# A change to a kernel

A Trainium2 kernel in raw Bass. Each change is traced through the code before it is run; then its result is given, and at the end why.

## The inputs

From the reference program:

~~~python
D_MODEL = 1024
BATCH = 1
SEQ = 256
DEPTH = 2
N_MIXERS = 2
N_A = (DEPTH + 1) // 2
N_B = DEPTH // 2
LRU_WIDTH = D_MODEL
N_LRU_BLOCKS = 4
LRU_BLOCK = LRU_WIDTH // N_LRU_BLOCKS
CONV_WIDTH = 4
LRU_C = 8.0
A_MIN = 0.9
A_MAX = 0.999
HEAD_DIM = 64
N_HEADS = D_MODEL // HEAD_DIM
Q_BLOCK = 128
D_FF = int(math.ceil(8 * D_MODEL / 3 / 256)) * 256
RMS_EPS = 1e-6
DEPTH_2 = 1
MOBA_HEADS = 8
MOBA_HEAD_DIM = 64
MOBA_WIDTH = MOBA_HEADS * MOBA_HEAD_DIM
MOBA_BLOCK = 256
MOBA_TOPK = 3
MOBA_QCHUNK = 128
HGRN_HEADS = 4
HGRN_KDIM = 128
HGRN_VDIM = 128
HGRN_WIDTH = HGRN_HEADS * HGRN_VDIM
HGRN_CHUNK = 64
LOG_DECAY_MASK = -1e4
EXP_CLIP = 30.0
REL_BUCKETS = 32
REL_MAX_DIST = 2048
PLE_DIM = 256
NEG_INF = -1e30
IN_COLS = (MOBA_WIDTH,) * 4 + (HGRN_HEADS * HGRN_KDIM,) * 2 + (HGRN_WIDTH,) * 2 + (D_MODEL,) * 2
IN_WIDTH = sum(IN_COLS)
_drawn_inputs = setup_inputs
def setup_inputs(seed=0):
    out = dict(first_inputs(seed))
    for name, value in second_inputs(seed + 1).items():
        if name != "x":
            out[name + "_2"] = value
    return out
def setup_inputs(seed=0):
    import zlib
    import numpy as np
    out = dict(_drawn_inputs(seed))
    spreads = {}
    factors = {'lru_gate_b': 8.0,
     'q_norm_gain_2': 8.0,
     'k_norm_gain_2': 8.0,
     'hgrn_out_gain_2': 4.085,
     'rel_bias_2': 5.824}
    for name, (base, spread) in spreads.items():
        noise = np.random.default_rng([zlib.crc32(name.encode()), seed]).standard_normal(out[name].shape)
        drawn = base * np.exp(spread * noise) if base else spread * noise
        out[name] = jnp.asarray(drawn.astype(out[name].dtype))
    for name, factor in factors.items():
        out[name] = (out[name] * factor).astype(out[name].dtype)
    return out
~~~

## The kernel

This version passes the check below. Parts that the changes do not touch are left out, as marked.

~~~python
from contextlib import ExitStack
import concourse.bass as bass
from concourse import mybir
F32 = mybir.dt.float32
F32R = mybir.dt.float32r
U32 = mybir.dt.uint32
ALU = mybir.AluOpType
ACT = mybir.ActivationFunctionType
P = 128
S = 256
D = 1024
DT = D // P
# ... lines 13 to 17 left out
RING = 4
AHEAD = 3
# ... lines 20 to 25 left out
GROUPS = 4
HGRN_HEADS = 4
HEAD_ORDER = (1, 2, 3, 0)
LEVELS = (0, 64, 32, 16, 8, 4, 2, 1, 128)
STAGES = {}
_c = _b = 0
for _name, _n, _banks in (
    ("rec_a", 3, 1), ("gates_a", 1, 4), ("rec_b", 1, 1), ("branch_a", 1, 1), ("gates_b", 1, 4),
# ... lines 34 to 38 left out
    STAGES[_name] = (_c, _n, _b)
# ... lines 40 to 42 left out
ROWS_A = (("mix_norm", 16), ("ffn_norm", 16), ("final_norm", 8), ("b_in", 16), ("conv_w", 32),
# ... lines 44 to 53 left out
CONST = {}
_r = 0
for _name, _n in (("ident", 128), ("mean_d", 128), ("anti", 128), ("suffix", 128), ("neg", 128),
                  ("mean_head", 128), ("mean_v", 128), ("causal", 384), ("levels", 8 * 128),
                  ("bucket", 384)):
    CONST[_name] = _r
    _r += _n
N_CONST = _r
# ... lines 62 to 64 left out
def build(nc, t, out):
    ctx = ExitStack()
    with ctx:
        def sb(name, shape, dt=F32):
            return ctx.enter_context(nc.sbuf_tensor(name, shape, dt))
        def sem(name):
# ... lines 71 to 74 left out
        const = sb("const", [P, N_CONST])
# ... lines 76 to 87 left out
        def over(name, kb, shape, dt=F32):
            return nc.alloc_sbuf_tensor_at("a_" + name, shape, dt, offset=base + int(kb * 1024))
# ... lines 90 to 103 left out
        p_tok = over("p_tok", 74, [P, 2, S])
        phi = over("phi", 76, [P, 2, S], F32R)
        plo = over("plo", 78, [P, 2, S], F32R)
        ghi = over("ghi", 0, [P, FFN_PAIRS, PAIR], F32R)
        glo = over("glo", 22, [P, FFN_PAIRS, PAIR], F32R)
        tg = over("tg", 44, [P, 2, PAIR])
        sg = over("sg", 48, [P, 2, PAIR])
        tu = over("tu", 70, [P, 2, PAIR])
        qa = over("qa", 0, [P, 2, 2, S])
        ka = over("ka", 4, [P, 2, 2, S])
# ... lines 114 to 120 stand in the diff
        fb = over("fb", 0, [P, 2, PAIR])
        score = over("score", 0, [P, HGRN_HEADS * 2, P])
        qb = over("qb", 4, [P, 2, PAIR])
        kb = over("kb", 8, [P, 2, PAIR])
        cum = over("cum", 12, [P, 1024])
        vb = over("vb", 16, [P, 2, 512])
        cross = over("cross", 20, [P, HGRN_HEADS, P])
        mq = over("mq", 22, [P, 4, S])
        mk = over("mk", 26, [P, 4, S])
        mv = over("mv", 30, [P, 2, 512])
# ... lines 131 to 154 left out
        bank = [ctx.enter_context(nc.psum_tensor(f"bank{n}", [P, PAIR], F32)) for n in range(8)]
        bias_dram = nc.dram_tensor("bias_scratch", (8, 384), F32, kind="Internal").ap()
        def cst(name, n=128):
            return const[:, CONST[name]:CONST[name] + n]
        ident = cst("ident")
# ... lines 160 to 168 left out
        s_x = [sem(f"x_in{n}") for n in range(2)]
        s_ident, s_gain, s_par, s_const, s_p, s_relb = map(
            sem, ("ident_in", "gain_in", "par_in", "const_in", "p_in", "relb_in"))
        raw_full = [sem(f"raw_full{n}") for n in range(RAWS)]
        hi_done, lo_dve, lo_pool = map(sem, ("hi_done", "lo_dve", "lo_pool"))
        chunk_done = sem("chunk_done")
        banks_read = sem("banks_read")
        gain_t, gain_done, par_t, par_done, relb_pad, bkt_t, bkt_done, bkt_out, bias_in, p_t, p_hi, p_lo = map(
            sem, ("gain_t", "gain_done", "par_t", "par_done", "relb_pad", "bkt_t", "bkt_done", "bkt_out", "bias_in", "p_t", "p_hi",
                  "p_lo"))
        xg_ready, x_hi, x_lo, sq_ready, ss_acc, ss_done, mean_ready, sd_ready, rs_ready = map(
            sem, ("xg_ready", "x_hi", "x_lo", "sq_ready", "ss_acc", "ss_done", "mean_ready",
                  "sd_ready", "rs_ready"))
        ms_ready = sem("ms_ready")
        rst_ready, rst_read = map(sem, ("rst_ready", "rst_read"))
        sp_abs, tap_ready, rc_ready, rc_hi, rc_lo, br_z, br_sq, br_cube, br_in, br_tanh = map(
            sem, ("sp_abs", "tap_ready", "rc_ready", "rc_hi", "rc_lo", "br_z", "br_sq", "br_cube", "br_in", "br_tanh"))
        lru_const, gate_mm, a_ready, m2_ready, ig_ready, ix_ready, mult_ready, y_ready, y_hi, y_lo = map(
            sem, ("lru_const", "gate_mm", "a_ready", "m2_ready", "ig_ready", "ix_ready", "mult_ready", "y_ready",
# ... lines 188 to 195 stand in the diff
        sc_mm, sc_read, nm_ready, p_exp, p_ready, pt_mm, pt_read, mpv_mm, mpv_read = map(
            sem, ("sc_mm", "sc_read", "nm_ready", "p_exp", "p_ready", "pt_mm", "pt_read",
                  "mpv_mm", "mpv_read"))
        gate_sig, ya_ready, ya_hi, ya_lo = map(sem, ("gate_sig", "ya_ready", "ya_hi", "ya_lo"))
        f_in, f_ready, k_sig, lv_sub, lv_exp, lv_ready, lv_mm, lv_read = map(
            sem, ("f_in", "f_ready", "k_sig", "lv_sub", "lv_exp", "lv_ready", "lv_mm", "lv_read"))
        yo_mm, yo_sq, yo_mean, yo_sd, yo_read, yb_ready, yb_hi, yb_lo = map(
            sem, ("yo_mm", "yo_sq", "yo_mean", "yo_sd", "yo_read", "yb_ready", "yb_hi", "yb_lo"))
        m_ready, m_hi, m_lo, fin_ready, y_t, y_read, y_out = map(
            sem, ("m_ready", "m_hi", "m_lo", "fin_ready", "y_t", "y_read",
                  "y_out"))
        dve_own, act_own = sem("dve_own"), sem("act_own")
# ... lines 208 to 223 left out
        def _(sp):
# ... lines 225 to 237 left out
            def stage(name, src, first=0, end=None):
                c0, n, _ = STAGES[name]
                for c in range(first, n if end is None else end):
# ... lines 241 to 256 left out
            sp.dma_start(const[:, 0:256], t["consts"][:, 0:256]).then_inc(s_ident, 16)
# ... lines 258 to 262 left out
            rows = (
                (0, "ffn_norm", t["ffn_norm"].rearrange("l (t p) -> (l t) p", p=P)),
# ... lines 265 to 284 left out
            sp.dma_start(const[:, 256:], t["consts"][:, 256:]).then_inc(s_const, 16)
# ... lines 286 to 289 left out
            stage("gates_a", lambda c: w_gate[0])
            stage("rec_b", lambda c: w_in[7])
            stage("branch_a", lambda c: w_in[0])
            stage("gates_b", lambda c: w_gate[1])
# ... lines 294 to 312 left out
        def _(pool):
            def lo(i, c):
                pool.wait_ge(hi_done, at(i, 4, c + 1))
                nc.gpsimd.tensor_tensor(
                    wlo[:, c % RING, HALF:], raw[:, c % RAWS, HALF:],
                    whi[:, c % RING, HALF:].bitcast(F32), ALU.subtract).then_inc(lo_pool, 1)
# ... lines 319 to 341 left out
            def to(end):
                first = (done[0] + 3) // 4
                if end // 4 - first >= 2:
                    for c in range(done[0], 4 * first):
                        lo(None, c)
                    with pool.Fori(first, end // 4) as i:
# ... lines 348 to 367 left out
            nxt = STAGES["lru_out"][0] + AHEAD
            to(nxt + 2)
            norm_sums(1, (1, 2))
            to(nxt + 3)
# ... lines 372 to 374 left out
            nxt = STAGES["attn_out"][0] + AHEAD
            to(nxt + 2)
            norm_sums(3, (1, 2))
            to(nxt + 3)
# ... lines 379 to 385 left out
        def _(pe):
# ... lines 387 to 400 left out
            def columns_part(c, b, hi, lo, k0, k1, ready, count, k_tiles=DT, cols=S):
# ... lines 402 to 405 left out
                for k in range(k0, k1):
                    if k % 2 == 0:
                        pe.wait_ge(ready, count + k // 2 + 1)
                    for q in range(cols // S):
                        for m in range(2):
                            last = product(bank[(b + q) % 4][:, m * S:(m + 1) * S], c % RING,
                                           k * cols + q * S + m * P, hi[:, k, :], lo[:, k, :],
                                           k == 0 and m == 0, k == k_tiles - 1, True)
                if k1 == k_tiles:
                    last.then_inc(chunk_done, 1)
            def columns_first(c, b, hi, lo, ready, count, k_tiles=DT, cols=S):
                columns_part(c, b, hi, lo, 0, k_tiles, ready, count, k_tiles, cols)
            def columns(i, c, b, hi, lo, k_tiles=DT, cols=S, tok=False):
                chunk_ready(i, c)
                for q in range(cols // S):
                    pe.wait_ge(banks_read, at(i, 4, b + q + 1))
                    dst = bank[(b + q) % 4]
                    for m in range(2):
                        for k in range(k_tiles):
                            ends = dict(start=k == 0, stop=k == k_tiles - 1)
                            d = dst[:, m * S:(m + 1) * S]
                            if tok:
                                last = product_tok(d, c % RING, k * cols, hi[:, k, m * P:(m + 1) * P],
                                                   lo[:, k, m * P:(m + 1) * P], **ends)
                            else:
                                last = product(d, c % RING, k * cols + q * S + m * P, hi[:, k, :],
                                               lo[:, k, :], **ends)
                last.then_inc(chunk_done, 1)
            def statistics(n):
                pe.wait_ge(ss_done, n + 1)
                nc.tensor.matmul(bank[7][:, 0:S], cst("mean_d"), ssum[:, 0:S], start=True, stop=False)
                nc.tensor.matmul(bank[7][:, 0:S], cst("mean_d"), ssum[:, S:], start=False, stop=True)\
                    .then_inc(mean_ready, 1)
            def token_factors(n, k):
                pe.wait_ge(rs_ready, n + 1)
                for m in range(2):
                    last = nc.tensor.matmul(bank[7][:, m:m + 1], rs[0:1, m * P:(m + 1) * P],
                                            ident[0:1, 0:1], start=True, stop=True)
                last.then_inc(rst_ready, 1)
# ... lines 445 to 447 left out
            for j in range(4):
                pe.wait_ge(s_x[j // 2], 16)
                for m in range(2):
                    for a in range(2):
                        f0 = (2 * j + m) * P
                        last = nc.tensor.transpose(bank[j][:, m * S + a * P:m * S + (a + 1) * P],
                                                   x_tok[:, a, f0:f0 + P], ident)
                last.then_inc(chunk_done, 1)
# ... lines 456 to 460 left out
            def table_and_p():
# ... lines 462 to 464 left out
                nc.tensor.matmul(bank[5][0:8, 0:384], relb,
                                 const[0:33, CONST["bucket"]:CONST["bucket"] + 384],
                                 start=True, stop=True).then_inc(bkt_t, 1)
                pe.wait_ge(s_p, 16)
                for m in range(2):
                    for a in range(2):
                        last = nc.tensor.transpose(bank[6][:, m * S + a * P:m * S + (a + 1) * P],
                                                   p_tok[:, a, m * P:(m + 1) * P], ident)
                last.then_inc(p_t, 1)
            def gates(name, n0):
                c, _, b0 = STAGES[name]
                chunk_ready(None, c)
                for q in range(4):
                    n = n0 + q % 2
# ... lines 479 to 481 left out
                    for m in range(2):
                        for k in range(2):
                            last = product(bank[(b0 + q) % 4][:, m * S:(m + 1) * S], c % RING,
                                           (2 * q + k) * S + m * P, rchi[:, 2 * n + k, :],
                                           rclo[:, 2 * n + k, :], k == 0, k == 1)
                    last.then_inc(gate_mm if q < 3 else chunk_done, 1)
# ... lines 488 to 494 left out
            gates("gates_a", 0)
            for name in ("rec_b", "branch_a"):
                columns(None, STAGES[name][0], STAGES[name][2], xhi, xlo)
            gates("gates_b", 2)
# ... lines 499 to 506 left out
            def relative_bias():
                pe.wait_ge(bias_in, 16)
                pe.wait_ge(sd_ready, 4)
                for n in range(4):
                    nc.tensor.matmul(bank[4 + n][:, :], cst("anti"),
                                     bias_rev[:, 2 * n:2 * n + 2, :].rearrange("p a n -> p (a n)"),
                                     start=True, stop=True).then_inc(bias_mm, 1)
            def ffn(layer):
# ... lines 515 to 525 left out
                def rows(i, c, hi, lo, first, final):
                    chunk_ready(i, c0 + c)
                    for m in range(DT):
                        for k in range(2):
                            last = product(bank[4 + m // 2][:, m % 2 * S:(m % 2 + 1) * S],
                                           (c0 + c) % RING, k * D + m * P, hi(k), lo(k),
                                           first and k == 0 and m % 2 == 0, final and k == 1, True)
                        if final and m in (1, 3, 5):
                            last.then_inc(acc_mm, 1)
                    last.then_inc(chunk_done, 1)
# ... lines 536 to 554 left out
            def logits(g):
                pe.wait_ge(banks_read, b0 + 3 * g + 1 + 5)
                for n in HEAD_ORDER:
                    r0, f = 64 * (n % 2), n // 2
                    if g == 0 and n == 3:
                        pe.wait_ge(rst_read, 1)
                    if g and n == 0:
                        pe.wait_ge(o_lo, g)
                    q = qa[r0:r0 + 64, g % 2, f, :]
                    k = ka[r0:r0 + 64, g % 2, f, :]
                    nc.tensor.matmul(bank[4 + n][:, 0:S], k[:, 0:P], q, start=True, stop=True)
                    nc.tensor.matmul(bank[4 + n][:, S:384], k[:, P:S], q[:, P:S], start=True, stop=True)\
                        .then_inc(z_mm, 1)
            def suffixes(g):
# ... lines 569 to 580 stand in the diff
                    pe.wait_ge(w_ready, 4 * g + n + 1)
                    r0, f = 64 * (n % 2), n // 2
                    dst = bank[4][r0:r0 + 64, f * S:(f + 1) * S]
                    v = va[:, g % 2, :, 64 * n:64 * n + 64]
                    nc.tensor.matmul(dst, v[:, 0, :], ww[:, n, 0:S], start=True, stop=False)
                    last = nc.tensor.matmul(dst[:, P:S], v[:, 1, :], ww[:, n, S:384],
                                            start=False, stop=True)
                last.then_inc(pv_mm, 1)
            for g in range(GROUPS):
                for q in range(3):
# ... lines 591 to 606 left out
            def attn_part(c, k0, k1):
                columns_part(c0a + c, b0a + c, o_h, o_l, k0, k1, o_lo, 0)
            for c in range(3):
                attn_part(c, 0, 6)
            suffixes(GROUPS - 1)
            attn_part(3, 0, 6)
            weighted_values(GROUPS - 1)
# ... lines 614 to 617 left out
            def head_squares(kind):
# ... lines 619 to 622 left out
                for n in range(2):
                    last = nc.tensor.matmul(bank[4 + 2 * kind + n][:, :], cst("mean_head"),
                                            src[:, n * PAIR:(n + 1) * PAIR], start=True, stop=True)
                last.then_inc(mss, 1)
# ... lines 627 to 636 left out
            def moba_transposes(g):
                for n in range(4):
                    pe.wait_ge(p_ready, 4 * g + n + 1)
                    for d0, s0 in ((0, S), (P, 0), (S, P)):
                        last = nc.tensor.transpose(bank[4 + n][:, d0:d0 + P], pp_[:, n, s0:s0 + P], ident)
                    last.then_inc(pt_mm, 1)
            def moba_values(g):
# ... lines 644 to 646 left out
                for n in range(4):
# ... lines 648 to 652 left out
                    last = nc.tensor.matmul(dst[:, P:S], mv[:, 1, 64 * hd:64 * hd + 64],
                                            pt[:, n, S:384], start=False, stop=True)
                last.then_inc(mpv_mm, 1)
            def level(j):
# ... lines 657 to 664 left out
                for n in range(HGRN_HEADS):
                    if LEVELS[j] == P:
                        last = nc.tensor.matmul(bank[pair][:, n * P:(n + 1) * P],
# ... lines 668 to 670 left out
                    for a in range(2):
                        u = 2 * n + a
                        last = nc.tensor.matmul(bank[pair + u // 4][:, u % 4 * P:(u % 4 + 1) * P],
                                                k[:, u * P:(u + 1) * P], q[:, u * P:(u + 1) * P],
                                                start=True, stop=True)
                last.then_inc(lv_mm, 1)
# ... lines 677 to 697 left out
            def hgrn_outputs():
                pe.wait_ge(lv_read, len(LEVELS))
                for n in range(HGRN_HEADS):
# ... lines 701 to 704 left out
                    last = nc.tensor.matmul(dst[:, P:S], v1, score[:, 2 * n + 1, :],
                                            start=False, stop=True)
                last.then_inc(yo_mm, 1)
            def hgrn_squares():
                pe.wait_ge(yo_sq, 1)
                for n in range(2):
                    last = nc.tensor.matmul(bank[6 + n][:, :], cst("mean_v"),
                                            e_even[:, n * PAIR:(n + 1) * PAIR], start=True, stop=True)
                last.then_inc(yo_mean, 1)
# ... lines 714 to 717 left out
            for q in range(2):
                pe.wait_ge(banks_read, b0 + q + 1)
                for m in range(2):
                    for k in range(4):
                        last = product(bank[(b0 + q) % 4][:, m * S:(m + 1) * S], c0 % RING,
# ... lines 723 to 726 left out
            last.then_inc(chunk_done, 1)
# ... lines 728 to 739 left out
            def to_tokens(j):
# ... lines 741 to 743 left out
                for a in range(2):
                    for m in range(2):
                        last = nc.tensor.transpose(
                            bank[4 + j][:, a * S + m * P:a * S + (m + 1) * P],
                            h[:, j, m * S + a * P:m * S + (a + 1) * P], ident)
                last.then_inc(y_t, 1)
# ... lines 750 to 755 left out
        def _(act):
# ... lines 757 to 761 left out
            def split(i, c):
                gate_chunks = sum(g <= c and g % RAWS == c % RAWS for g in
                                  (STAGES["gates_a"][0], STAGES["gates_b"][0]))
                act.wait_ge(raw_full[c % RAWS], at(i, 32, 16 * (c // RAWS + 1 + gate_chunks)))
                act.wait_ge(chunk_done, at(i, 4, c + 1))
                nc.scalar.activation(whi[:, c % RING, :], raw[:, c % RAWS, :], ACT.Copy)\
                    .then_inc(hi_done, 1)
            def ahead(c):
                if c + AHEAD < CHUNKS:
                    split(None, c + AHEAD)
# ... lines 772 to 793 left out
            def norm_hi(xn, j):
                act.wait_ge(xg_ready, 4 * xn + j + 1)
                nc.scalar.activation(pair(xhi, j), xg[:, j % 2, :], ACT.Copy).then_inc(x_hi, 1)
# ... lines 797 to 803 left out
            def take_x(j):
                act.wait_ge(chunk_done, j + 1)
                nc.scalar.activation(h[:, j, :], bank[j][:, :], ACT.Copy).then_inc(banks_read, 1)
# ... lines 807 to 813 left out
            split(None, 0)
# ... lines 815 to 818 left out
            for c in range(1, AHEAD):
                split(None, c)
            norm_root(0)
            def rec_hi(j):
                act.wait_ge(rc_ready, j + 1)
                nc.scalar.activation(pair(rchi, j), rc[:, j, :], ACT.Copy).then_inc(rc_hi, 1)
            def gate_sigmoids(name, n0):
                c, _, b0 = STAGES[name]
                act.wait_ge(banks_read, b0 - 1 + 5)
                for q in range(4):
                    if q < 3:
                        act.wait_ge(gate_mm, 3 * (n0 // 2) + q + 1)
                    else:
                        act.wait_ge(chunk_done, c + 5)
                    n = n0 + q % 2
                    for m in range(2):
                        cols = slice(m * S, (m + 1) * S)
                        f = COL["gate_b"] + DT * (q // 2) + 2 * n + m
                        ins = nc.scalar.activation((rg, ig)[q // 2][:, n, cols],
                                                   bank[(b0 + q) % 4][:, cols], ACT.Sigmoid,
                                                   bias=par[:, f:f + 1])
# ... lines 840 to 851 stand in the diff
                        act.wait_ge(a_ready, 4 * n0 + 4)
                    nc.scalar.activation(rg[:, f // 2, cols], rg[:, f // 2, cols], ACT.Tanh,
                                         scale=c8[:, f:f + 1]).then_inc(a_ready, 1)
            def gate_root(n0):
                for n in (n0, n0 + 1):
                    act.wait_ge(m2_ready, n + 1)
                    nc.scalar.activation(rg[:, n, :], rg[:, n, :], ACT.Sqrt).then_inc(mult_ready, 1)
            def branch_square(c):
                act.wait_ge(br_z, c + 1)
                nc.scalar.activation(gsq[:, c % 2, :], gel[:, c, :], ACT.Square).then_inc(br_sq, 1)
# ... lines 862 to 865 left out
            def y_hi_of(n):
                act.wait_ge(y_ready, n + 1)
                nc.scalar.activation(pair(yhi, n), rc[:, n, :], ACT.Copy).then_inc(y_hi, 1)
# ... lines 869 to 878 left out
            ahead(c0)
            lam = par[:, COL["lam"]:COL["lam"] + 8]
            act.wait_ge(par_done, 1)
            link(nc.scalar.activation(sp_a, lam, ACT.Abs))
            link(nc.scalar.activation(sp_a, sp_a, ACT.Exp, scale=-1.0))
            nc.scalar.activation(lb_b, lb_a, ACT.Exp)
            nc.scalar.activation(sp_a, sp_a, ACT.Ln, bias=1.0).then_inc(sp_abs, 1)
            last_tap("rec_a", 0, 0)
            last_tap("rec_a", 1, 1)
            rec_hi(0)
# ... lines 889 to 911 stand in the diff
            gate_decay(2)
            ahead(c0 + 1)
# ... lines 914 to 922 stand in the diff
            y_hi_of(2)
            branch_square(3)
            branch_tanh(3)
            y_hi_of(3)
            c0 = STAGES["lru_out"][0]
            ahead(c0 + 1)
            for c in range(4):
                norm_pair(1, 1, c)
                if c >= 2:
                    ahead(c0 + c)
            def ffn(layer):
# ... lines 934 to 936 left out
                def gated(i, c, q, par_q):
                    split(i, c0 + c + AHEAD)
# ... lines 939 to 941 left out
                    split(i, c0 + c + 1 + AHEAD)
                    act.wait_ge(act_ready, at(i, 2, FFN_PAIRS * layer + q + 1))
                    dst = ghi[:, q, :] if i is None else ghi[:, i * 2 + q, :]
                    nc.scalar.activation(dst, tu[:, par_q, :], ACT.Copy).then_inc(g_hi, 1)
                gated(None, 0, 0, 0)
                if layer:
                    for q in range(4):
                        act.wait_ge(bias_mm, q + 1)
                        nc.scalar.activation(pair(bias, q), bank[4 + q][:, :], ACT.Copy)\
# ... lines 951 to 955 left out
                split(None, c0 + AHEAD)
                with act.Fori(0, 2) as i:
                    for j in range(4):
                        split(i, c0 + 1 + j + AHEAD)
                for c in (9, 10):
                    split(None, c0 + c + AHEAD)
            ffn(0)
            for j in range(4):
                norm_pair(2, 2, j)
            norm_root(2)
            c0, _, b0 = STAGES["qkv"]
            def whole(tensor):
                return tensor[:, :, :].rearrange("p a n -> p (a n)")
            def log_terms(g):
                act.wait_ge(z_read, 4 * g + 4)
                link(nc.scalar.activation(whole(ee), whole(zz), ACT.Abs))
                link(nc.scalar.activation(whole(ee), whole(ee), ACT.Exp, scale=-1.0))
# ... lines 973 to 978 stand in the diff
                    nc.scalar.activation(ww[:, n, :], zz[:, n, :], ACT.Exp).then_inc(w_ready, 1)
            def outputs(g):
                act.wait_ge(pv_mm, g + 1)
                nc.scalar.activation(ohi[:, g, :], bank[4][:, :], ACT.Copy).then_inc(o_hi, 1)
            for g in range(GROUPS):
                for q in range(3):
                    ahead(c0 + 3 * g + q)
                    if q == 0 and g >= 2:
# ... lines 987 to 997 stand in the diff
            src = bass.AP(bias_dram.tensor, 0, [[1, P], [384, 8], [1, S]])
            act.dma_start(bias_rev[:, :, :], src).then_inc(bias_in, 16)
            c0 = STAGES["attn_out"][0]
            for c in range(4):
                if c == 0:
                    ahead(c0 + 1)
                norm_pair(3, 3, c)
                if c >= 2:
                    ahead(c0 + c)
# ... lines 1007 to 1013 left out
            def head_square(kind):
                act.wait_ge(banks_read, b0 + 2 * kind + 2 + 4)
                src, dst = ((mq, e_even), (mk, qe))[kind]
                nc.scalar.activation(dst[:, :], whole(src), ACT.Square).then_inc(msq, 1)
# ... lines 1018 to 1034 left out
            def moba_copies(g):
                for n in range(4):
                    act.wait_ge(pt_mm, 4 * g + n + 1)
                    nc.scalar.activation(pt[:, n, :], bank[4 + n][:, 0:384], ACT.Copy)\
# ... lines 1039 to 1054 left out
            def split_out(n, ready, src, dst, done):
                act.wait_ge(ready, n + 1)
                nc.scalar.activation(dst, src, ACT.Copy).then_inc(done, 1)
# ... lines 1058 to 1060 left out
            for c in range(24):
                ahead(c0 + c)
                if c == 0:
                    norm_root(4)
                    for j in range(4):
                        norm_square(5, j)
                if c == 1:
                    act.wait_ge(ms_ready, 1)
                    nc.scalar.activation(sq[:, 0, 0:S], xg[:, 0, 0:S], ACT.Sqrt, bias=eps)\
                        .then_inc(sd_ready, 1)
# ... lines 1071 to 1078 stand in the diff
                    moba_exp(0)
                if c == 8:
                    decay_exp()
                if c == 9:
                    moba_copies(0)
                    decay_ln()
                if c == 10:
                    nc.scalar.activation(whole(kb), whole(fb), ACT.Sigmoid, scale=-1.0).then_inc(k_sig, 1)
                    sigmoid_to_tmp(8, qb[:, 0, :])
                    sigmoid_to_tmp(9, qb[:, 1, :])
# ... lines 1089 to 1139 left out
            for j in range(4):
                act.wait_ge(y_t, j + 1)
                nc.scalar.activation(y_tok[:, :, j * S:(j + 1) * S],
                                     bank[4 + j][:, :].rearrange("p (a n) -> p a n", a=2),
                                     ACT.Copy).then_inc(y_read, 1)
        @block.vector
        def _(dve):
# ... lines 1147 to 1153 left out
            def split(i, c):
                dve.wait_ge(hi_done, at(i, 4, c + 1))
                nc.vector.tensor_tensor(wlo[:, c % RING, :HALF], raw[:, c % RAWS, :HALF],
                                        whi[:, c % RING, :HALF].bitcast(F32), ALU.subtract)\
                    .then_inc(lo_dve, 1)
            def ahead(c):
                if c + AHEAD < CHUNKS:
                    split(None, c + AHEAD)
# ... lines 1162 to 1176 left out
            def norm_lo(xn, j):
                dve.wait_ge(x_hi, 4 * xn + j + 1)
                nc.vector.tensor_tensor(pair(xlo, j), xg[:, j % 2, :], pair(xhi, j).bitcast(F32),
                                        ALU.subtract).then_inc(x_lo, 1)
# ... lines 1181 to 1189 left out
            def gains(name, layer=0):
                return par[:, COL[name] + layer * DT:COL[name] + (layer + 1) * DT]
            def norm(xn, gain, update, splits, paced=True):
                for j in range(4):
                    update(j)
                    norm_gain(xn, j, gain)
                    if paced:
                        norm_lo(xn, j)
                    elif j:
                        norm_lo(xn, j - 1)
                    for c in splits[j]:
                        split(None, c)
                if not paced:
                    norm_lo(xn, 3)
# ... lines 1204 to 1213 left out
            norm(0, gains("mix_norm"), lambda j: dve.wait_ge(banks_read, j + 1),
                 ((), (), (), (0,)), paced=False)
            split(None, 1)
            split(None, 2)
            dve.wait_ge(par_t, 1)
            link(nc.vector.tensor_copy(par[:, 16:], bank[6][:, 16:N_A + N_B]))
            link(nc.vector.tensor_tensor(lb_a, par[:, COL["lb"]:COL["lb"] + 4],
                                         par[:, COL["lb"]:COL["lb"] + 4], ALU.subtract))
# ... lines 1222 to 1224 left out
            def lru_constants():
# ... lines 1226 to 1233 left out
                link(nc.vector.tensor_tensor(lbv, lb_a, lb_a, ALU.subtract))
# ... lines 1235 to 1272 left out
            def conv_lo(j):
                dve.wait_ge(rc_ready, j + 1)
                dve.wait_ge(rc_hi, j + 1)
                nc.vector.tensor_tensor(pair(rclo, j), rc[:, j, :], pair(rchi, j).bitcast(F32),
                                        ALU.subtract).then_inc(rc_lo, 1)
            def branch(name, c, j):
                c0, _, b0 = STAGES[name]
                dve.wait_ge(banks_read, b0 + c - 1 + 5)
                evacuate(None, c0 + c, b0 + c, gel[:, j, :])
                read(b0 + c)
                for m in range(2):
                    z = gel[:, j, m * S:(m + 1) * S]
                    ins = nc.vector.tensor_scalar(z, z, col("b_in", 2 * j + m), None, ALU.add)
                ins.then_inc(br_z, 1)
# ... lines 1287 to 1318 left out
            def output_lo(n):
                dve.wait_ge(y_ready, n + 1)
                dve.wait_ge(y_hi, n + 1)
                nc.vector.tensor_tensor(pair(ylo, n), rc[:, n, :], pair(yhi, n).bitcast(F32),
                                        ALU.subtract).then_inc(y_lo, 1)
            c0 = STAGES["rec_a"][0]
            recurrent("rec_a", 0, 0)
            ahead(c0)
            recurrent("rec_a", 1, 1)
            convolve(0)
            convolve(1)
            conv_lo(0)
            ahead(c0 + 1)
            conv_lo(1)
            recurrent("rec_a", 2, 2)
# ... lines 1334 to 1351 stand in the diff
            ahead(STAGES["gates_b"][0])
            branch_poly(0)
            scan(0)
            scan(1)
            c0 = STAGES["branch_b"][0]
            ahead(c0)
            branch_gelu(0)
            output(0)
            branch("branch_b", 0, 1)
            one_less_a2(2)
            one_less_a2(3)
            ahead(c0 + 1)
            branch_poly(1)
            output_lo(0)
# ... lines 1366 to 1376 stand in the diff
            branch("branch_b", 2, 3)
            ahead(STAGES["lru_out"][0])
            output_lo(2)
            branch_poly(3)
            branch_cube(3)
            branch_gelu(3)
            output(3)
            output_lo(3)
            c0l, _, b0l = STAGES["lru_out"]
            def lru_residual(j):
# ... lines 1387 to 1394 left out
            nxt = c0l + AHEAD
            norm(1, gains("ffn_norm"), lru_residual, ((nxt + 1,), (), (), (nxt + 2, nxt + 3)))
            def ffn(layer):
# ... lines 1398 to 1400 left out
                def gated(i, c, q, par_q):
                    split(i, c0 + c + AHEAD)
                    evacuate(i, c0 + c, b0 + c, tg[:, par_q, :])
                    split(i, c0 + c + 1 + AHEAD)
# ... lines 1405 to 1417 left out
                    nc.vector.tensor_tensor(dst, tu[:, par_q, :], hi.bitcast(F32), ALU.subtract)\
# ... lines 1419 to 1425 left out
                split(None, c0 + AHEAD)
                with dve.Fori(0, 2) as i:
                    for j in range(4):
                        split(i, c0 + 1 + j + AHEAD)
                for c in (9, 10):
                    split(None, c0 + c + AHEAD)
# ... lines 1432 to 1442 left out
            norm(2, gains("mix_norm", 1), ffn_residual(0), ((), (), (), ()), paced=False)
            norm_factor(2)
            c0, _, b0 = STAGES["qkv"]
            def masked_logits(g, heads):
                for n in heads:
                    dve.wait_ge(z_mm, 4 * g + HEAD_ORDER.index(n) + 1)
                    nc.vector.tensor_tensor(zz[:, n, :], bank[4 + n][:, 0:384], cst("causal", 384), ALU.add)\
                        .then_inc(z_read, 1)
            def neg_log_fail(g):
# ... lines 1452 to 1460 stand in the diff
                    dve.wait_ge(s_mm, 4 * g + n + 1)
                    nc.vector.tensor_tensor(zz[:, n, :], zz[:, n, :], bank[4 + n][:, 0:384], ALU.add)\
                        .then_inc(arg_ready, 1)
            def outputs(g):
                dve.wait_ge(o_hi, g + 1)
                nc.vector.tensor_tensor(olo[:, g, :], bank[4][:, :], ohi[:, g, :].bitcast(F32),
                                        ALU.subtract).then_inc(o_lo, 1)
# ... lines 1468 to 1477 stand in the diff
                    if g and q == 0:
                        logits_out(g - 1)
                    ahead(c)
                    if g and q == 1:
                        neg_log_fail(g - 1)
                    if g and q == 2:
                        exponents(g - 1)
                    if q == 0:
                        dve.wait_ge(chunk_done, c + 5)
                        nc.vector.scalar_tensor_tensor(out=whole(qa[:, g % 2]), in0=bank[b % 4][:, :],
                                                       scalar=0.125, in1=rs[:, :], op0=ALU.mult,
                                                       op1=ALU.mult).then_inc(banks_read, 1)
                    if q == 1:
                        evacuate(None, c, b, whole(ka[:, g % 2]))
                    if q == 2:
                        if g == 0:
                            token_factors(0)
# ... lines 1495 to 1499 left out
            c0a, _, b0a = STAGES["attn_out"]
            logits_out(GROUPS - 1)
            ahead(c0a)
            neg_log_fail(GROUPS - 1)
            exponents(GROUPS - 1)
            outputs(GROUPS - 1)
            def attn_residual(j):
                dve.wait_ge(chunk_done, c0a + j + 5)
                nc.vector.tensor_tensor(h[:, j, :], bank[(b0a + j) % 4][:, :], h[:, j, :], ALU.add)\
# ... lines 1509 to 1515 stand in the diff
            rs1 = xg[:, 1, 0:S]
            def first_factor():
                norm_factor(4)
                link(nc.vector.tensor_copy(rs1, rs[:, 0:S]))
            def second_factor():
                dve.wait_ge(mean_ready, 6)
                link(nc.vector.tensor_tensor(xg[:, 0, 0:S], bank[7][:, 0:S], rs1, ALU.mult))
                nc.vector.tensor_tensor(xg[:, 0, 0:S], xg[:, 0, 0:S], rs1, ALU.mult).then_inc(ms_ready, 1)
            def both_factors():
# ... lines 1525 to 1581 left out
            def decay_sum():
                dve.wait_ge(f_ready, 1)
                nc.vector.memset(ones[:, :], 1.0)
                link(nc.vector.scalar_tensor_tensor(out=lf[:, :], in0=whole(fb), scalar=0.0,
                                                    in1=lf[:, :], op0=ALU.min, op1=ALU.subtract))
# ... lines 1587 to 1599 left out
            def level_start(j):
# ... lines 1601 to 1606 left out
                nc.vector.tensor_tensor(e[:, :].rearrange("p (b t) -> p b t", t=2 * m), v, mid,
                                        ALU.subtract).then_inc(lv_sub, 1)
# ... lines 1609 to 1623 left out
            def level_read(j):
# ... lines 1625 to 1629 left out
                mask = cst("levels", 1024)[:, j * P:(j + 1) * P].bitcast(U32)\
# ... lines 1631 to 1637 left out
            for c in range(24):
# ... lines 1639 to 1714 left out
                if c == 23:
                    for n in range(2):
                        dve.wait_ge(ya_ready, n + 1)
                        dve.wait_ge(ya_hi, n + 1)
                        nc.vector.tensor_tensor(pair(yalo, n), ya[:, n, :], pair(yahi, n).bitcast(F32),
                                                ALU.subtract).then_inc(ya_lo, 1)
# ... lines 1721 to 1736 left out
            for n in range(2):
# ... lines 1738 to 1740 left out
                nc.vector.tensor_tensor(pair(yblo, n), ke[:, cols], pair(ybhi, n).bitcast(F32),
                                        ALU.subtract).then_inc(yb_lo, 1)
# ... lines 1743 to 1752 left out
            for c in range(2):
# ... lines 1754 to 1762 left out
                for n in (2 * c, 2 * c + 1):
                    dve.wait_ge(m_ready, n + 1)
                    dve.wait_ge(m_hi, n + 1)
                    nc.vector.tensor_tensor(pair(mlo, n), ga[:, n, :], pair(mhi, n).bitcast(F32),
                                            ALU.subtract).then_inc(m_lo, 1)
            c0, _, b0 = STAGES["out2"]
            for c in range(4):
                ahead(c0 + c)
                dve.wait_ge(chunk_done, c0 + c + 5)
                nc.vector.tensor_tensor(h[:, c, :], bank[(b0 + c) % 4][:, :], h[:, c, :], ALU.add)\
                    .then_inc(banks_read, 1)
                read(b0 + c)
                dve.sem_inc(xg_ready, 1)
                dve.wait_ge(x_hi, 20 + c + 1)
# ... lines 1777 to 1786 stand in the diff
                ahead(c0 + c)
                read(b0 + c)
                link(nc.vector.tensor_tensor(xg[:, c % 2, :], xg[:, c % 2, :], ple[:, c, :], ALU.mult))
                nc.vector.tensor_tensor(h[:, c, :], h[:, c, :], xg[:, c % 2, :], ALU.add)\
                    .then_inc(fin_ready, 1)
def constants():
    import numpy as np
    c = np.zeros((P, N_CONST), np.float32)
    def put(name, value, off=0):
        value = np.asarray(value, np.float32)
        c[:value.shape[0], CONST[name] + off:CONST[name] + off + value.shape[1]] = value
# ... lines 1798 to 1800 left out
    put("suffix", -1.0 * (k >= q))
    put("neg", -np.ones((P, P)))
# ... lines 1803 to 1815 left out
_INS = ["x", "mix_norm", "ffn_norm", "final_norm", "lru_w_in", "lru_b_in", "lru_conv_w", "lru_conv_b",
# ... lines 1817 to 1837 left out
~~~

## The check

Each version is built for the chip and then run in the instruction-level simulator with its race detector on. The run must end, and the outputs must be finite and agree with the reference within bounds. A version can fail by a data race, a semaphore race, a deadlock, NaN or inf, wrong values, a read of memory that it has not written, or a refusal by the build. The simulator fills memory that was never written with NaN and refuses most reads of bytes that still belong to an earlier tile.

## Change 1, to the kernel above

~~~diff
--- before.py
+++ after.py
@@ -114,7 +114,9 @@
         va = over("va", 8, [P, 2, 2, S])
         zz = over("zz", 12, [P, 4, 384])
         ee = over("ee", 18, [P, 4, 384])
-        nl = over("nl", 24, [P, 4, 384])
+        nlhi = over("nlhi", 24, [P, 4, 384], F32R)
+        nllo = over("nllo", 52, [P, 4, 384], F32R)
+        suffix_r = over("suffix_r", 58, [P, 2 * P], F32R)
         ww = over("ww", 30, [P, 4, 384])
         ohi = over("ohi", 36, [P, 4, PAIR], F32R)
         olo = over("olo", 44, [P, 4, PAIR], F32R)
@@ -188,8 +190,8 @@
                   "y_hi", "y_lo"))
         sig_ready, silu_ready, act_ready, g_hi, g_lo, acc_mm, acc_read = map(
             sem, ("sig_ready", "silu_ready", "act_ready", "g_hi", "g_lo", "acc_mm", "acc_read"))
-        z_mm, z_read, l_ready, nl_ready, s_mm, arg_ready, w_ready, pv_mm, o_hi, o_lo = map(
-            sem, ("z_mm", "z_read", "l_ready", "nl_ready", "s_mm", "arg_ready", "w_ready",
+        z_mm, z_read, l_ready, sp_ready, nl_hi, nl_ready, s_mm, arg_ready, w_ready, pv_mm, o_hi, o_lo = map(
+            sem, ("z_mm", "z_read", "l_ready", "sp_ready", "nl_hi", "nl_ready", "s_mm", "arg_ready", "w_ready",
                   "pv_mm", "o_hi", "o_lo"))
         bias_mm, bias_read, msq, mss, msd, mn_ready = map(
             sem, ("bias_mm", "bias_read", "msq", "mss", "msd", "mn_ready"))
@@ -569,12 +571,15 @@
                 pe.wait_ge(z_read, 4 * g + 4)
                 for n in range(4):
                     pe.wait_ge(nl_ready, 4 * g + n + 1)
-                    nc.tensor.matmul(bank[4 + n][:, 0:S], cst("suffix"), nl[:, n, 0:S],
-                                     start=True, stop=False)
-                    nc.tensor.matmul(bank[4 + n][:, P:S], cst("neg"), nl[:, n, S:384],
-                                     start=False, stop=True)
-                    nc.tensor.matmul(bank[4 + n][:, S:384], cst("suffix"), nl[:, n, S:384],
-                                     start=True, stop=True).then_inc(s_mm, 1)
+                    first, last, neg = bank[4 + n][:, 0:S], bank[4 + n][:, S:384], suffix_r[:, P:]
+                    tri = suffix_r[:, 0:P]
+                    nc.tensor.matmul(first, tri, nlhi[:, n, 0:S], start=True, stop=False)
+                    nc.tensor.matmul(first, tri, nllo[:, n, 0:S], start=False, stop=False)
+                    nc.tensor.matmul(first[:, P:S], neg, nlhi[:, n, S:384], start=False, stop=False)
+                    nc.tensor.matmul(first[:, P:S], neg, nllo[:, n, S:384], start=False, stop=True)
+                    nc.tensor.matmul(last, tri, nlhi[:, n, S:384], start=True, stop=False)
+                    nc.tensor.matmul(last, tri, nllo[:, n, S:384], start=False, stop=True)\
+                        .then_inc(s_mm, 1)
             def weighted_values(g):
                 pe.wait_ge(banks_read, b0 + 3 * g + 2 + 5)
                 for n in range(4):
@@ -840,12 +845,14 @@
                     ins.then_inc(banks_read, 1)
                 act.wait_ge(banks_read, b0 + 3 + 5)
                 act.sem_inc(ig_ready, 2)
-            def gate_decay(n0):
+            def gate_decay(n0, between=None):
                 act.wait_ge(lru_const, 1)
                 for f in range(2 * n0, 2 * n0 + 4):
                     cols = slice(f % 2 * S, (f % 2 + 1) * S)
                     nc.scalar.activation(av[:, f // 2, cols], rg[:, f // 2, cols], ACT.Exp,
                                          scale=nc8[:, f:f + 1]).then_inc(a_ready, 1)
+                if between:
+                    between()
                 for f in range(2 * n0, 2 * n0 + 4):
                     cols = slice(f % 2 * S, (f % 2 + 1) * S)
                     if f == 2 * n0:
@@ -889,23 +896,22 @@
             ahead(c0 + 1)
             rec_hi(1)
             last_tap("rec_a", 2, 2)
+            gate_sigmoids("gates_a", 0)
+            rec_hi(2)
             ahead(c0 + 2)
-            rec_hi(2)
             ahead(STAGES["gates_a"][0])
-            gate_sigmoids("gates_a", 0)
             act.wait_ge(bkt_done, 1)
             act.dma_start(bias_dram, bucket_bias[:, :]).then_inc(bkt_out, 16)
             ahead(STAGES["rec_b"][0])
             last_tap("rec_b", 0, 3)
-            gate_decay(0)
-            rec_hi(3)
+            gate_decay(0, between=lambda: rec_hi(3))
+            ahead(STAGES["branch_a"][0])
+            gate_sigmoids("gates_b", 2)
+            ahead(STAGES["gates_b"][0])
             act.wait_ge(p_t, 1)
             nc.scalar.activation(phi[:, :, :].rearrange("p a n -> p (a n)"), bank[6][:, :],
                                  ACT.Copy).then_inc(p_hi, 1)
-            ahead(STAGES["branch_a"][0])
             gate_root(0)
-            ahead(STAGES["gates_b"][0])
-            gate_sigmoids("gates_b", 2)
             c0 = STAGES["branch_b"][0]
             ahead(c0)
             branch_tanh(0)
@@ -914,9 +920,9 @@
             act.wait_ge(bkt_out, 16)
             y_hi_of(0)
             gate_root(2)
+            ahead(c0 + 2)
             branch_square(2)
             branch_tanh(1)
-            ahead(c0 + 2)
             branch_tanh(2)
             y_hi_of(1)
             ahead(STAGES["lru_out"][0])
@@ -973,6 +979,10 @@
                 for n in range(2):
                     part = ee[:, 2 * n:2 * n + 2, :].rearrange("p a n -> p (a n)")
                     nc.scalar.activation(part, part, ACT.Ln, bias=1.0).then_inc(l_ready, 1)
+            def fail_hi(g):
+                for n in range(4):
+                    act.wait_ge(sp_ready, 4 * g + n + 1)
+                    nc.scalar.activation(nlhi[:, n, :], ee[:, n, :], ACT.Copy).then_inc(nl_hi, 1)
             def weights(g):
                 for n in range(4):
                     act.wait_ge(arg_ready, 4 * g + n + 1)
@@ -987,11 +997,16 @@
                         outputs(g - 2)
                     if q == 0 and g >= 1:
                         log_terms(g - 1)
+                        fail_hi(g - 1)
                     if q == 2 and g >= 1:
                         weights(g - 1)
+                    if q == g == 0:
+                        nc.scalar.activation(suffix_r[:, :],
+                                             const[:, CONST["suffix"]:CONST["suffix"] + 2 * P], ACT.Copy)
             ahead(STAGES["attn_out"][0])
             outputs(GROUPS - 2)
             log_terms(GROUPS - 1)
+            fail_hi(GROUPS - 1)
             weights(GROUPS - 1)
             outputs(GROUPS - 1)
             act.wait_ge(bkt_out, 16)
@@ -1071,8 +1086,8 @@
                 if c == 2:
                     head_square(0)
                 if c == 4:
+                    head_square(1)
                     head_root(0)
-                    head_square(1)
                 if c == 5:
                     head_root(1)
                 if c == 7:
@@ -1334,18 +1349,18 @@
             dve.wait_ge(bkt_t, 1)
             nc.vector.tensor_copy(bucket_bias[:, :], bank[5][0:8, 0:384]).then_inc(bkt_done, 1)
             convolve(2)
+            conv_lo(2)
             ahead(c0 + 2)
-            conv_lo(2)
             ahead(STAGES["gates_a"][0])
             lru_constants()
             ahead(STAGES["rec_b"][0])
             recurrent("rec_b", 0, 3)
             convolve(3)
             conv_lo(3)
+            branch("branch_a", 0, 0)
             one_less_a2(0)
             one_less_a2(1)
             ahead(STAGES["branch_a"][0])
-            branch("branch_a", 0, 0)
             dve.wait_ge(p_hi, 1)
             nc.vector.tensor_tensor(whole(plo), bank[6][:, :], whole(phi).bitcast(F32),
                                     ALU.subtract).then_inc(p_lo, 1)
@@ -1366,11 +1381,11 @@
             branch("branch_b", 1, 2)
             scan(2)
             scan(3)
+            ahead(c0 + 2)
             branch_poly(2)
             branch_gelu(1)
             branch_cube(2)
             output(1)
-            ahead(c0 + 2)
             branch_gelu(2)
             output(2)
             output_lo(1)
@@ -1452,9 +1467,13 @@
                 dve.wait_ge(z_read, 4 * g + 4)
                 for n in range(4):
                     dve.wait_ge(l_ready, 2 * g + n // 2 + 1)
-                    nc.vector.scalar_tensor_tensor(out=nl[:, n, :], in0=zz[:, n, :], scalar=0.0,
+                    nc.vector.scalar_tensor_tensor(out=ee[:, n, :], in0=zz[:, n, :], scalar=0.0,
                                                    in1=ee[:, n, :], op0=ALU.max, op1=ALU.add)\
-                        .then_inc(nl_ready, 1)
+                        .then_inc(sp_ready, 1)
+                for n in range(4):
+                    dve.wait_ge(nl_hi, 4 * g + n + 1)
+                    nc.vector.tensor_tensor(nllo[:, n, :], ee[:, n, :], nlhi[:, n, :].bitcast(F32),
+                                            ALU.subtract).then_inc(nl_ready, 1)
             def exponents(g):
                 dve.wait_ge(nl_ready, 4 * g + 4)
                 for n in range(4):
@@ -1468,10 +1487,10 @@
             def logits_out(g):
                 if g:
                     dve.wait_ge(w_ready, 4 * g)
-                masked_logits(g, HEAD_ORDER[:3])
+                masked_logits(g, HEAD_ORDER[:1])
                 if g:
                     outputs(g - 1)
-                masked_logits(g, HEAD_ORDER[3:])
+                masked_logits(g, HEAD_ORDER[1:])
             for g in range(GROUPS):
                 for q in range(3):
                     c, b = c0 + 3 * g + q, b0 + 3 * g + q
@@ -1509,7 +1528,10 @@
                     .then_inc(banks_read, 1)
                 read(b0a + j)
             nxt = c0a + AHEAD
-            norm(3, gains("ffn_norm", 1), attn_residual, ((nxt + 1,), (), (), (nxt + 2, nxt + 3)))
+            norm(3, gains("ffn_norm", 1), attn_residual,
+                 ((nxt + 1,), (), (), ()), paced=False)
+            split(None, nxt + 2)
+            split(None, nxt + 3)
             ffn(1)
             link(nc.vector.tensor_tensor(two_gains, gains("final_norm"), gains("norm_gain"), ALU.mult))
             norm(4, two_gains, ffn_residual(1), ((), (), (), ()), paced=False)
@@ -1777,10 +1799,10 @@
                 nc.vector.tensor_tensor(pair(xlo, c), h[:, c, :], pair(xhi, c).bitcast(F32),
                                         ALU.subtract).then_inc(x_lo, 1)
             c0, _, b0 = STAGES["ple"]
-            ahead(c0)
             dve.wait_ge(chunk_done, c0 + 5)
             for n in range(4):
                 nc.vector.tensor_copy(ple[:, n, :], bank[(b0 + n) % 4][:, :]).then_inc(banks_read, 1)
+            ahead(c0)
             read(b0 + 3)
             c0, _, b0 = STAGES["ple_gate"]
             for c in range(4):
~~~

### Trace

1. The hunks in order.
   - Overlays: `nl` becomes `nlhi` (24 KiB, F32R); `nllo` (52 KiB) and `suffix_r` (58 KiB) are new.
   - Semaphores: `sp_ready` and `nl_hi` are added.
   - PE `suffixes`: three fp32 products per head become six F32R products into banks 4 to 7.
   - ACT `gate_decay`: gains a `between` callback.
   - ACT LRU order: `gate_sigmoids`, `rec_hi` and several `ahead` calls move.
   - ACT branch_b: `ahead(c0 + 2)` moves up.
   - ACT `fail_hi`: new; called after `log_terms`. `suffix_r` is written at g = q = 0.
   - ACT MoBA: `head_square(1)` goes before `head_root(0)`.
   - DVE LRU: `conv_lo(2)`, `branch("branch_a", 0, 0)` and `ahead(c0 + 2)` move.
   - DVE `neg_log_fail`: the sum goes into `ee`, then a second loop makes `nllo`.
   - DVE `logits_out`: one head, not three, precedes `outputs`.
   - DVE `norm(3, ...)`: becomes unpaced, with two splits after it. PLE `ahead(c0)` moves down.

2. Overlay arithmetic. One [4, 384] fp32 tile is 6,144 bytes. `nlhi` covers 24 to 30 KiB, up to `ww` at 30. `ohi` is 36 to 44 and `olo` 44 to 52, each 8 KiB. `nllo` takes 52 to 58, and `suffix_r`, 256 words, takes 58 to 59. No printed attention tile overlaps them. Other overlays in the omitted lines may use 52 to 59 KiB, so that part cannot be decided.

3. Does `suffix_r` hold the right columns, loaded before ACT reads them? `CONST` lists "suffix" then "neg", each 128 wide, so `suffix_r[:, 0:P]` and `suffix_r[:, P:]` match `tri` and `neg`. The constants arrive under `s_const`. ACT passes `act.wait_ge(bkt_done, 1)` earlier; that follows `bkt_t`, whose matmul reads the "bucket" columns of the same DMA. The exact wait of `table_and_p` is in omitted lines. PE reads `suffix_r` after `nl_ready`, which follows `nl_hi` from a later ACT copy. The Trainium skill's PSUM page calls ScalarE's queue strict FIFO, and increments attached to engine instructions fire on completion.

4. PSUM groups in `suffixes`. `first` opens with `start=True` on columns 0 to 255, and three products add to it. Then `last` opens with `start=True` on 256 to 383 and clears the bank's bits. By the Trainium skill's PSUM page only bits are cleared, not data. No later product adds to columns 0 to 255, and the `nllo` product adds where the preceding `tri` product set bits. The sum is sound. Both operands of each product are F32R, and the output tile is F32.

5. LRU moves. Can `gate_sigmoids("gates_a", 0)` stand before `rec_hi(2)`? Its `n` values are 0 and 1, so PE reads `rchi` tiles 0 to 3, made by `rec_hi(0)` and `rec_hi(1)`. The gates chunk is 3, split by `ahead(c0)` with c0 = 0. The wait `banks_read >= b0 - 1 + 5` is 3 - 1 + 5 = 7: four from `take_x` and three from `recurrent` on DVE. DVE reaches `recurrent("rec_a", 2, 2)` before `conv_lo(2)`, so nothing there needs `rec_hi(2)`.

6. `gate_decay(0, between=...)` calls `rec_hi(3)`, which needs `convolve(3)`. DVE reaches that before `one_less_a2(0)`, so it does not depend on the later Tanh loop. `gate_sigmoids("gates_b", 2)` needs `banks_read` of 9 - 1 + 5 = 13, including branch_a's evacuation. DVE now runs that branch before `one_less_a2` and before its `p_hi` wait. This closes without a cycle in the printed lines.

7. The branch_b `ahead(c0 + 2)` moves up on both engines. ACT issues it before `branch_square(2)` and DVE before `branch_poly(2)`, so DVE's `hi_done` wait has an earlier ACT source.

8. The attention pipeline: can ACT sit in `fail_hi` while DVE needs ACT? ACT's loop runs `ahead(c0 + 3 * g + q)`, and at q = 0, g >= 1, `log_terms(g - 1)` and then `fail_hi(g - 1)`. The latter begins `act.wait_ge(sp_ready, 4 * g + n + 1)`. `sp_ready` is raised only in DVE's `neg_log_fail`, called in the loop under `if g and q == 1`, after `ahead(c)`.

9. First trip, g = 0, with c0 the first qkv chunk. ACT splits chunks c0+3, c0+4 and c0+5, taking `hi_done` to c0+6, and writes `suffix_r`. DVE's three `ahead` calls wait for c0+4, c0+5 and c0+6. `logits_out`, `neg_log_fail` and `fail_hi` are skipped, so this trip completes.

10. Second trip, g = 1, q = 0. ACT's `ahead(c0 + 3)` splits chunk c0+6, giving `hi_done` = c0+7. DVE runs `logits_out(0)`, raising `z_read` to 4, then `ahead(c0 + 3)`, which waits for c0+7 and passes. ACT's `log_terms(0)` sees `z_read` = 4 and raises `l_ready` to 2. ACT then enters `fail_hi(0)` and waits for `sp_ready >= 1`; the count is 0.

11. DVE moves to q = 1 with c = c0+4. Before `neg_log_fail(0)` it runs `ahead(c0 + 4)`, which is `split(None, c0 + 7)` and opens with `dve.wait_ge(hi_done, at(i, 4, c + 1))`, that is c0+8. `hi_done` stands at c0+7. The missing increment is in ACT's own `ahead(c0 + 4)`, first call of its q = 1 body and behind `fail_hi(0)` in program order.

12. Could another increment break the cycle? The only printed `then_inc(hi_done, 1)` is in ACT's `split`, and DVE's trip 0 waits match ACT's counts exactly, so ACT holds no spare chunk. The guard `c + AHEAD < CHUNKS` holds, since attn_out and ffn stages follow. `sp_ready` has one writer. ACT waits on DVE for `sp_ready`, and DVE waits on ACT for `hi_done`; neither can advance. In the old code ACT left `log_terms` without waiting for `neg_log_fail`, and the first wait on its results came through `weights` at q = 2, after ACT's q = 1 split.

13. The remaining places come later. After the loop, `fail_hi(GROUPS - 1)` follows ACT's `ahead(STAGES["attn_out"][0])`, and DVE's matching `ahead(c0a)` needs just that split, so the tail has no such cycle. In `logits_out`, head 0 is still masked after `outputs(g - 1)`, as PE's `o_lo` wait needs. The `norm(3)`, MoBA and PLE moves lie beyond the stop.

14. Weighing. The cycle of steps 10 to 12 depends on fixed program order in two in-order streams, so it occurs on every schedule at g = 1. The overlay question of step 2 is undecided and has no printed conflict. The forecast is a deadlock between ACT in `fail_hi(0)` and DVE in `ahead(c0 + 4)`.

Verdict before the run: it deadlocks (chance of passing: 3 in 100).

### Result

The version deadlocked.

~~~text
DeadlockException: Deadlock detected!
simulate(): machine quiescent with 46 timeline(s) still parked — deadlock:
  core 0 I-2714: parked on SemWait { wait: SyncWait { sync_type: semaphore, id: 171, ant_name: Some("nl_ready"), wait_mode: sem_ge_imm, wait_value: Some(1), wait_reg: None }, receive_overhead_ns: 29 }
  core 0 I-2733: parked on DeviceA
~~~

## Trying a fix

Steps 10 to 12 found this cycle. The message's `nl_ready` with `wait_value: Some(1)` is PE's first wait in `suffixes(0)`, a third waiter behind ACT's `fail_hi(0)` and DVE's `ahead(c0 + 4)`. ACT must split that chunk before `fail_hi`. The printed tail already does.

~~~diff
--- before.py
+++ after.py
@@ -998,4 +998,5 @@
                     if q == 0 and g >= 1:
                         log_terms(g - 1)
+                    if q == 1 and g >= 1:
                         fail_hi(g - 1)
                     if q == 2 and g >= 1:
~~~

ACT's q = 1 split now precedes `fail_hi(g - 1)`, so DVE can pass its own split and raise `sp_ready`; `nl_hi` and `nl_ready` follow before q = 2. No count changes. DVE passes `s_mm` and `w_ready` before the next group's tiles are written, so reuse looks ordered. What remains is `nllo` at 52 KiB against left-out overlays, F32R accuracy, and the moved `norm(3)`, MoBA and PLE lines, which the first run never reached. These risks look modest. Chance of passing: 85 in 100.

The patched version passed the check.

The run confirms that the cycle is gone and that the `nllo` overlay and the moved lines pass together; none was tested alone, and the patched version was not run on a chip. The patch cures the fault and gives up `fail_hi` ahead of ACT's q = 1 split. "PE's first wait in `suffixes(0)`" is false: `pe.wait_ge(z_read, 4 * g + 4)` comes first. "ACT must" is too strong: DVE raising `sp_ready` before its own split wait would also serve.

## Why change 1 failed

The deciding rule comes from the code: in two in-order streams, a wait for the other stream must not stand ahead of an increment that the other needs before it can raise the awaited count. Before the change, ACT left `log_terms` at q = 0 without needing `neg_log_fail`, so DVE's split wait ahead of it was harmless. A chip would hang too (not run); the Trainium skill's debugging page lists an unsatisfiable set of semaphore waits as a cause of hangs.

The trace in hindsight. Steps 10 to 12 decided it, and their counts recompute correctly, as do 7 and 13 for the `banks_read` waits in steps 5 and 6. Step 13 holds for the tail, which the patched version keeps.

The trace did not name PE's wait on `nl_ready`, where the message shows a parked instruction; it follows from the same cycle.

Steps 2 and 3 left open the 52 to 59 KiB overlays and the constants wait, which rest on left-out lines. The patched version keeps both and passes in the simulator, which settles nothing about the chip. No second fault showed.

To carry over. When a change adds a wait on one engine for another engine's result, compare program order in both streams: list what the waiting engine still owes the other, here the next `hi_done`, and check that the other does not need it before producing the awaited result.
